# Two-layer S5 and SSD sequence trunk with modulated norms and MLPs

A Trainium2 kernel in Tile, and a series of changes to it. Each change is traced through the code, then its result is given.

The kernel holds 1024 channels as eight 128-partition tiles and 1024 positions as two halves of 512, and runs an S5 block with a GLU, an SSD block, an MLP after each, and a final norm. Weights arrive by DMA in "raw" tiles, and `split` turns them into high and low float32r parts in "whi" and "wlo" tiles, so that `mm3` can build each product from three matmuls in PSUM. Generators such as `s5_uproj` and `s5_main` are stepped in turn, so the order of their `next` calls is the order of the code. Results pass between stages through DRAM scratch such as `K.uscr`, `K.kscr` and `K.gscr`. The framework makes each read wait for the writes that stand before it in the code, and a new tile wait until every access to an earlier tile in its slot is done.

## The inputs

The reference program's inputs, by name, type and shape:

~~~text
x: float32 [1, 1024, 1024]
c: float32 [1, 1024]
ada_w: float32 [2, 1024, 6144]
ada_b: float32 [2, 6144]
norm_mix_g: float32 [2, 1024]
norm_mlp_g: float32 [2, 1024]
mlp_w1: float32 [2, 1024, 4096]
mlp_w2: float32 [2, 4096, 1024]
s5_w_in: float32 [1, 1024, 1024]
s5_lambda_re: float32 [1, 64, 64]
s5_lambda_im: float32 [1, 64, 64]
s5_log_dt: float32 [1, 64]
s5_b_re: float32 [1, 64, 64, 16]
s5_b_im: float32 [1, 64, 64, 16]
s5_c_re: float32 [1, 64, 16, 64]
s5_c_im: float32 [1, 64, 16, 64]
s5_d: float32 [1, 1024]
s5_w_glu: float32 [1, 1024, 2048]
s5_b_glu: float32 [1, 2048]
m2_w_in: float32 [1, 1024, 5152]
m2_conv_w: float32 [1, 4, 3072]
m2_conv_b: float32 [1, 3072]
m2_dt_bias: float32 [1, 32]
m2_a_log: float32 [1, 32]
m2_d: float32 [1, 32]
m2_norm_g: float32 [1, 2048]
m2_w_out: float32 [1, 2048, 1024]
final_norm_g: float32 [1024]
~~~

## The kernel

This version passes the check below. Parts that the changes do not touch are left out, as marked.

~~~python
import math
import struct
from contextlib import ExitStack
from types import SimpleNamespace
import concourse.bass as bass
import concourse.tile as tile
from concourse import mybir
from concourse.masks import make_identity
from concourse._compat import with_exitstack
F32 = mybir.dt.float32
F32R = mybir.dt.float32r
I32 = mybir.dt.int32
AF = mybir.ActivationFunctionType
ALU = mybir.AluOpType
PSUM = bass.MemoryType.PSUM
DRAM = bass.MemoryType.DRAM
P = 128
D = 1024
L = 1024
HT = 512
KT = D // P
EARLY = 5
DOWN = "b11", "t3", "t2", "b22", "t1", "t4", "b21"
UPS = 14
EPS = 1e-5
MAGIC = 12582912.0
TWO_PI = 6.283185
C_ADAB = 0
C_GMIX = 96
C_GMLP = 112
C_GFIN = 128
C_BGLU = 136
C_CONVW = 152
C_CONVB = 248
C_D = 272
C_NG = 288
C_N = 304
def bits(v):
    return struct.unpack("I", struct.pack("f", v))[0]
def unbits(v):
    return struct.unpack("f", struct.pack("I", v))[0]
def half_of(half):
    return slice(half * HT, half * HT + HT)
def blk(i, n=P):
    return slice(i * n, i * n + n)
def psum(K):
    K.turn += 1
    i = K.turn % (6 if K.wide else 4)
    if i >= 4:
        return K.pw.tile([P, 512], F32, tag="pw", name="pd")
    return (K.ps if i < 2 or not K.psb else K.psb).tile([P, 512], F32, tag="ps", name="pd")
def psw(K):
    return K.pw.tile([P, 512], F32, tag="pw", name="pm")
def tmp(K, name):
    return K.tmp.tile([P, 512], F32, tag="t", bufs=6, name=name)
def split(K, hi, lo, src):
    K.nc.scalar.copy(hi, src)
    K.nc.vector.tensor_tensor(lo, src, hi.bitcast(F32), op=ALU.subtract)
def unit(K, src, n=1024):
    return unit_of(K, unit_raw(K, src, n), n)
def unit_raw(K, src, n=1024):
    raw = K.raw.tile([P, 1024], F32, tag="raw", name="raw")[:, 0:n]
    K.nc.sync.dma_start(raw, src)
    return raw
def unit_of(K, raw, n=1024):
    K.wturn = (K.wturn + 1) % len(K.wring)
    wt = K.wring[K.wturn]
    hi = wt.tile([P, 1024], F32R, tag="whi", name="whi")[:, 0:n]
    lo = wt.tile([P, 1024], F32R, tag="wlo", name="wlo")[:, 0:n]
    split(K, hi, lo, raw)
    return hi, lo
def unit_ring(K, *pools):
    K.wring, K.wturn = list(pools), -1
def mm3(K, ps, terms, start=True, stop=True, more=False):
    n = len(terms)
    for i, (wh, wl, xh, xl) in enumerate(terms):
        K.nc.tensor.matmul(ps, wh, xh, start=start and i == 0, stop=False, skip_group_check=more)
        K.nc.tensor.matmul(ps, wh, xl, start=False, stop=False, skip_group_check=more)
        K.nc.tensor.matmul(ps, wl, xh, start=False, stop=stop and i == n - 1, skip_group_check=more)
def project(K, u, h, half, p=None, ks=range(KT)):
    p = p or psum(K)
    wh, wl = u
    terms = [(wh[:, blk(k)], wl[:, blk(k)], *h[k][half]) for k in ks]
    mm3(K, p, terms, ks[0] == 0, ks[-1] == KT - 1)
    return p
def rsqrt(K, y, v):
    V = K.nc.vector
    n = v.shape[1]
    i = K.tmp.tile([P, n], I32, tag="rsi", name="rsi")
    t = K.tmp.tile([P, n], F32, tag="rst", name="rst")
# ... lines 91 to 98 left out
def pss(K):
    return K.pss.tile([P, 512], F32, tag="pss", name="pn")
def spread(K, y, bank=pss):
    pb = bank(K)
    for j in range(4):
        K.nc.tensor.matmul(pb[:, blk(j)], y[:, j:j + 1].to_broadcast([P, P]), K.ident, start=True, stop=True)
    return pb
def rstd_half(K, xs, bank=pss, between=lambda: None):
    nc = K.nc
    ss = tmp(K, "ss")
    for k, xa in enumerate(xs):
        if k == 0:
            nc.scalar.activation(ss, xa, AF.Square)
        else:
            sq = tmp(K, "sq")
            nc.scalar.activation(sq, xa, AF.Square)
            nc.vector.tensor_tensor(ss, ss, sq, op=ALU.add)
    pt = pss(K)
    for j in range(4):
        nc.tensor.matmul(pt[:, j:j + 1], ss[:, blk(j)], K.ones, start=True, stop=True)
    v = K.tmp.tile([P, 4], F32, tag="rsv", name="rsv")
    nc.vector.tensor_scalar(v, pt[:, 0:4], 1.0 / D, EPS, op0=ALU.mult, op1=ALU.add)
    y = K.tmp.tile([P, 4], F32, tag="rsy", name="rsy")
    rsqrt(K, y, v)
    between()
    return spread(K, y, bank)
def rstd_first(K, x):
    nc = K.nc
    pr = [psw(K), psw(K)]
    for k in range(KT):
        for f in range(2):
            sq = tmp(K, "sq")
            nc.scalar.activation(sq, x[k][f], AF.Square)
            nc.tensor.matmul(pr[f][0:1], K.ones, sq, start=k == 0, stop=k == KT - 1)
    pt = columns(K, pr)
    v = K.tmp.tile([P, 8], F32, tag="rfv", name="rfv")
    nc.vector.tensor_scalar(v, pt[:, 0:8], 1.0 / D, EPS, op0=ALU.mult, op1=ALU.add)
    y = K.tmp.tile([P, 8], F32, tag="rfy", name="rfy")
    rsqrt(K, y, v)
    return [spread(K, y[:, f * 4:f * 4 + 4], psw) for f in range(2)]
def norm_steps(K, x, half, each, bank, order):
    nc = K.nc
    ss = K.br.tile([P, HT], F32, tag="ss", name="ss", bufs=1)
    for n, k in enumerate(order):
        if n == 0:
            nc.scalar.activation(ss, x[k][half], AF.Square)
        else:
            sq = tmp(K, "sq")
            nc.scalar.activation(sq, x[k][half], AF.Square)
            nc.vector.tensor_tensor(ss, ss, sq, op=ALU.add)
        yield
    yield
    pt = bank(K)
    for j in range(4):
        nc.tensor.matmul(pt[:, j:j + 1], ss[:, blk(j)], K.ones, start=True, stop=True)
    v = K.tmp.tile([P, 4], F32, tag="rsv", name="rsv")
    nc.vector.tensor_scalar(v, pt[:, 0:4], 1.0 / D, EPS, op0=ALU.mult, op1=ALU.add)
    y = K.tmp.tile([P, 4], F32, tag="rsy", name="rsy")
    rsqrt(K, y, v)
    for _ in range(4):
        yield
    pb = spread(K, y, bank)
    yield
    for k in order:
        each(k, pb)
        yield
def norm_tile(K, x, h, pb, G, sh):
    t = tmp(K, "nt")
    K.nc.vector.scalar_tensor_tensor(t, x, G, pb, op0=ALU.mult, op1=ALU.mult)
    shift_split(K, t, h, sh)
def shift_split(K, t, h, sh):
    hi, lo = h
    K.nc.scalar.activation(hi, t, AF.Identity, bias=sh)
    K.nc.vector.scalar_tensor_tensor(lo, t, sh, hi.bitcast(F32), op0=ALU.add, op1=ALU.subtract)
def h_tile(K, k, half, s, dtype=F32R):
    nm = f"h{k}{half}{'hl'[s]}"
    return K.hp.tile([P, HT], dtype, tag=nm, name=nm)
def h_half(K, h, half):
    for k in range(KT):
        h[k][half] = (h_tile(K, k, half, 0), h_tile(K, k, half, 1))
def h_new():
    return [[None, None] for _ in range(KT)]
def x_tiles(pool, order=range(KT)):
    x = h_new()
    for k in order:
        for f in range(2):
            x[k][f] = pool.tile([P, HT], F32, tag=f"x{k}{f}", name=f"x{k}{f}")
    return x
def x_load(K, x, src, ks=range(KT)):
    for k in ks:
        for f in range(2):
            K.nc.sync.dma_start(x[k][f], src[k, :, half_of(f)])
def together(main, other, ratio):
    for _ in main:
        for _ in range(ratio):
            next(other, None)
def drain(gen):
    for _ in gen:
        pass
def mod_rows(K, pool, c):
    nc = K.nc
    t = K.raw.tile([P, 1024], F32, tag="raw", name="craw")
    nc.sync.dma_start(t, c.to_broadcast([P, D]))
    K.cond = pool.tile([P, D], F32, name="cond")
    nc.scalar.activation(K.cond, t, AF.Tanh, scale=0.5)
    nc.vector.scalar_tensor_tensor(K.cond, K.cond, 1.0, t, op0=ALU.add, op1=ALU.mult)
def mod_setup(K):
    nc = K.nc
    cc, tc = K.tmp.tile([P, 8], F32, tag="cc", name="cc"), K.tmp.tile([P, 8], F32, tag="ct", name="ct")
    nc.scalar.dma_start(cc, K.io.ccol)
    nc.scalar.activation(tc, cc, AF.Tanh, scale=0.5)
    K.condc = K.const.tile([P, 8], F32, name="condc")
    nc.vector.scalar_tensor_tensor(K.condc, tc, 1.0, cc, op0=ALU.add, op1=ALU.mult)
    K.mod = K.const.tile([P, 96], F32, name="mod")
    K.G = K.const.tile([P, 32], F32, name="G")
def mod_block(K, ada, i, j):
    nc = K.nc
    o = i * 48 + j * 8
    acc = K.tmp.tile([P, 8], F32, tag="macc", name="macc")
    for k in range(8):
        mod_dot(K, ada[i, j * 8 + k], acc[:, k:k + 1])
        if k < 7:
            yield
    m = K.mod[:, o:o + 8]
    nc.vector.scalar_tensor_tensor(
        m, acc, 0.5, K.cst[:, C_ADAB + o:C_ADAB + o + 8], op0=ALU.mult, op1=ALU.add
    )
    if j in (1, 4):
        s = i * 2 + (j == 4)
        g0 = (C_GMLP if j == 4 else C_GMIX) + i * 8
        nc.vector.scalar_tensor_tensor(
            K.G[:, s * 8:s * 8 + 8], m, 1.0, K.cst[:, g0:g0 + 8], op0=ALU.add, op1=ALU.mult
        )
    yield
def mod_dot(K, w, acc):
    pool, bufs = (K.adap, K.nada) if K.adap else (K.raw, 4)
    r = pool.tile([P, 1024], F32, tag="ada" if K.adap else "raw", name="ada", bufs=bufs)
    K.nc.sync.dma_start(r, w)
    K.nc.vector.scalar_tensor_tensor(r, r, 1.0, K.cond, op0=ALU.mult, op1=ALU.mult, accum_out=acc)
def columns(K, rows):
    nc = K.nc
    pt = pss(K)
    for f, r in enumerate(rows):
        row = tmp(K, "row")
        nc.scalar.copy(row[0:1], r[0:1])
        for j in range(4):
            o = pt[:, f * 4 + j:f * 4 + j + 1]
            nc.tensor.matmul(o, row[0:1, blk(j)], K.ones[0:1], start=True, stop=True)
    return pt
def mod_first(K, units):
    nc, V, io = K.nc, K.nc.vector, K.io
    def tile():
        return K.adap.tile([P, 1024], F32, tag="ada", name="ada", bufs=K.nada)
    blocks, rows = [], {}
    for j in range(4):
        t = tile().rearrange("p (k c) -> p k c", k=2)
        nc.sync.dma_start(t, io.ada0[2 * j:2 * j + 2, :, 0:HT].rearrange("k p c -> p k c"))
        blocks.append(t)
    gb, gh = [K.tmp.tile([P, 8], F32, tag=t, name=t, bufs=1) for t in ("fgb", "fgh")]
    g0 = K.cst[:, C_GMIX:C_GMIX + 8]
    V.scalar_tensor_tensor(gb, K.cst[:, C_ADAB + 8:C_ADAB + 16], 1.0, g0, op0=ALU.add, op1=ALU.mult)
    V.tensor_scalar(gh, g0, 0.5, None, op0=ALU.mult)
    for i in (8, 9, 10, 11):
        rows[i] = tile()
        nc.sync.dma_start(rows[i], io.ada[0, i])
    units()
    pr = psum(K)
    for k in range(KT):
        nc.tensor.matmul(
            pr[0:1], K.condc[:, k:k + 1], blocks[k // 2][:, k % 2], start=k == 0, stop=k == KT - 1
        )
    pt = columns(K, [pr])
    V.scalar_tensor_tensor(
        K.mod[:, 0:4], pt[:, 0:4], 0.5, K.cst[:, C_ADAB:C_ADAB + 4], op0=ALU.mult, op1=ALU.add
    )
    acc = K.tmp.tile([P, 16], F32, tag="mac0", name="mac0", bufs=1)
    def row(i):
        if i not in rows:
            rows[i] = tile()
            nc.sync.dma_start(rows[i], io.ada[0, i])
        r, a = rows[i], acc[:, i:i + 1]
        V.scalar_tensor_tensor(r, r, 1.0, K.cond, op0=ALU.mult, op1=ALU.mult, accum_out=a)
        if i < 8:
            nc.scalar.activation(
                K.mod[:, i:i + 1], a, AF.Identity, scale=0.5, bias=K.cst[:, C_ADAB + i:C_ADAB + i + 1]
            )
        else:
            k = i - 8
            nc.scalar.activation(
                K.G[:, k:k + 1], a, AF.Identity, scale=gh[:, k:k + 1], bias=gb[:, k:k + 1]
            )
    for k in range(KT):
        if k >= 4:
            row(k)
        row(8 + k)
        yield k
def mod_gate(K, ada, k):
    V = K.nc.vector
    acc = K.tmp.tile([P, 1], F32, tag="mac1", name="mac1")
    mod_dot(K, ada[0, 16 + k], acc)
    m = K.mod[:, 16 + k:17 + k]
    V.scalar_tensor_tensor(m, acc, 0.5, K.cst[:, C_ADAB + 16 + k:C_ADAB + 17 + k], op0=ALU.mult, op1=ALU.add)
    V.tensor_scalar(K.g1h[:, k:k + 1], m, 0.5, None, op0=ALU.mult)
def mods(K, ada, i, js):
    for j in js:
        yield from mod_block(K, ada, i, j)
def modv(K, i, j):
    return K.mod[:, i * 48 + j * 8:i * 48 + j * 8 + 8]
def up_save(K, x, half, save):
    for k in range(KT):
        K.nc.gpsimd.dma_start(save[k, :, half_of(half)], x[k][half])
def up_first(K, x, G, sh, save):
    nc, V = K.nc, K.nc.vector
    h = h_new()
    h_half(K, h, 0)
    up_save(K, x, 0, save)
    pb = rstd_half(K, [x[k][0] for k in range(KT)])
    for k in range(KT):
        t, (hi, lo) = x[k][0], h[k][0]
        V.scalar_tensor_tensor(t, t, G[:, k:k + 1], pb, op0=ALU.mult, op1=ALU.mult)
        nc.scalar.activation(hi, t, AF.Identity, bias=sh[:, k:k + 1])
        V.scalar_tensor_tensor(lo, t, sh[:, k:k + 1], hi.bitcast(F32), op0=ALU.add, op1=ALU.subtract)
    return SimpleNamespace(b11=[h[k][0] for k in range(4)], b21=[h[4 + k][0] for k in range(4)])
def up_second(K, pan, pool, x, G, sh, save):
    nc, V = K.nc, K.nc.vector
    def panel(nm):
        return [
            tuple(pool.tile([P, HT], F32R, tag=f"{nm}{j}{s}", name=f"{nm}{j}{s}") for s in "hl") for j in range(4)
        ]
# ... lines 328 to 331 left out
    dsh = K.tmp.tile([P, 4], F32, tag="dsh", name="dsh")
# ... lines 333 to 362 left out
def of_pair(m):
    i = m // 2 * 4 + m % 2
    return i, i + 2
class Up:
    def __init__(self, K, w1, bscr, sscr, cscr):
        self.K, self.w1, self.bscr, self.sscr, self.cscr = K, w1, bscr, sscr, cscr
    def bank(self, m):
        K = self.K
        return (K.ps if m % 4 < 2 else K.psb).tile([P, 512], F32, tag="ps", name="px")
    def second_bank(self):
        return self.K.pw.tile([P, 512], F32, tag="pw", name="pv")
    def product(self, p, u, o, panel, start):
        w = [a[:, o:o + HT] for a in u]
        mm3(self.K, p, [(w[0][:, blk(j)], w[1][:, blk(j)], *panel[j]) for j in range(4)], start, more=True)
    def held(self, p, name, to=None):
        t = tmp(self.K, name)
        if to is None:
            self.K.nc.scalar.copy(t, p)
        else:
            self.K.nc.vector.tensor_tensor(t, to, p, op=ALU.add)
        return t
    def act(self, t, p=None, on_act=False):
        nc = self.K.nc
        if p is not None:
            nc.vector.tensor_tensor(t, t, p, op=ALU.add)
        if on_act:
            nc.scalar.activation(t, t, AF.Relu)
            nc.scalar.activation(t, t, AF.Square)
        else:
            nc.vector.scalar_tensor_tensor(t, t, 0.0, t, op0=ALU.max, op1=ALU.mult)
        return t
    def put(self, nm, m, t):
        self.K.nc.gpsimd.dma_start(self.bscr[DOWN.index(nm)][m // 2][m % 2], t)
    def minus(self, nm, m, a, b, to=None):
        t = to if to is not None else self.K.to.tile([P, HT], F32, tag="tt", name="tt", bufs=4)
        self.K.nc.vector.tensor_tensor(t, a, b, op=ALU.subtract)
        self.put(nm, m, t)
        return t
    def early(self, m, pan):
        nc = self.K.nc
        u0 = unit(self.K, self.w1[of_pair(m)[0]])
        X, Z = self.bank(m), self.second_bank()
        self.product(X, u0, 0, pan.b11, True)
        s1 = self.held(X, "s1")
        nc.gpsimd.dma_start(self.sscr[m], s1)
        self.product(Z, u0, HT, pan.b21, True)
        nc.gpsimd.dma_start(self.cscr[m], self.act(self.held(Z, "s1z", s1), None, True))
    def sums(self, m, pool, late):
        K, V, g = self.K, self.K.nc.vector, SimpleNamespace(m=m)
        r0, r1 = g.raws = [unit_raw(K, self.w1[i]) for i in of_pair(m)]
        g.u0 = unit_of(K, r0) if late else None
        a22 = pool.tile([P, 1024], F32R, tag="br", name="a22", bufs=2)
        g.a22 = a22[:, 0:HT], a22[:, HT:]
        split(K, *g.a22, r1[:, HT:])
        V.tensor_tensor(r1[:, HT:], r1[:, 0:HT], r1[:, HT:], op=ALU.add)
        V.tensor_tensor(r1[:, 0:HT], r0[:, 0:HT], r1[:, 0:HT], op=ALU.subtract)
        V.tensor_tensor(r0[:, 0:HT], r1[:, HT:], r0[:, 0:HT], op=ALU.subtract)
        V.tensor_tensor(r0[:, HT:], r0[:, HT:], r0[:, 0:HT], op=ALU.subtract)
        return g
    def units(self, g):
        g.u1 = unit_of(self.K, g.raws[0])
        g.u2 = unit_of(self.K, g.raws[1])
# ... lines 425 to 442 left out
    def middle(self, g, pan):
        K, m = self.K, g.m
        if not g.u0:
            g.b12 = self.K.to.tile([P, HT], F32, tag="b12", name="b12", bufs=2)
# ... lines 447 to 454 left out
    def last(self, g, pan):
        self.product(g.X, g.u1, HT, pan.b22, False)
    def finish(self, g):
        K, m = self.K, g.m
        if g.s is None:
            b11 = K.to.tile([P, HT], F32, tag="b12", name="r", bufs=2)
            K.nc.scalar.activation(b11, g.X, AF.Relu)
            self.act(b11)
        else:
            b11 = self.act(g.s, g.X, True)
        self.put("b11", m, b11)
        t1 = self.minus("t1", m, g.b12, b11, g.b12)
        t2 = self.minus("t2", m, g.b22, t1)
        self.minus("t4", m, g.b21, t2)
def mlp_down(K, pool, x, bscr, w2, gate, xscr, mid, extra):
    nc, V = K.nc, K.nc.vector
    held = [h_tile(K, p % 8, 0, p // 8, F32) for p in range(16)]
    A11, A12, A21, A22 = range(4)
    def block(s, a, i):
        return w2[s, i, :, a * 256:a * 256 + 256].rearrange("i p c -> p i c")
    def raw_w(q, s, after):
        if q == 0:
            for j in range(2):
                if after is not None:
                    nc.scalar.copy(held[2 * s + j][:, 0:1], after)
                d = held[2 * s + j].rearrange("p (i c) -> p i c", i=2)
                nc.sync.dma_start(d, block(s, A11, slice(2 * j, 2 * j + 2)))
            return None
        raws = []
        for a in ((A21,), (A22,), (A12,), (A21, A22), (A22,), (A12,))[q - 1]:
            t = K.raw.tile([P, 1024], F32, tag="raw", name="raw")
            if q < 3 and after is not None:
                nc.scalar.copy(t[:, 0:1], after)
            nc.sync.dma_start(t.rearrange("p (i c) -> p i c", i=4), block(s, a, slice(0, 4)))
            raws.append(t)
        return raws
    def raw_b(q, s):
        if q == 0:
            t = K.raw.tile([P, 1024], F32, tag="raw", name="br")
        else:
            t = (K.wz, pool)[s // 2 % 2].tile([P, 1024], F32, tag="br", name="br", bufs=2)
        t = t.rearrange("p (a t) -> p a t", a=2)
        nc.sync.dma_start(t, bscr[q][s].rearrange("a p t -> p a t"))
        return t
    def split_w(q, s, raw):
        wt = K.wring[(K.wturn + 1) % len(K.wring)]
        hd = held[2 * s:2 * s + 2]
        if q == 4:
            V.tensor_tensor(raw[0], raw[0], raw[1], op=ALU.add)
        if q > 2:
            return unit_of(K, raw[0])
        K.wturn = (K.wturn + 1) % len(K.wring)
        hi = wt.tile([P, 1024], F32R, tag="whi", name="whi")
        lo = wt.tile([P, 1024], F32R, tag="wlo", name="wlo")
        for j in range(2):
            c = half_of(j)
            if q == 1:
                V.tensor_tensor(hd[j], hd[j], raw[0][:, c], op=ALU.subtract)
            elif q == 2:
                V.tensor_tensor(hd[j], raw[0][:, c], hd[j], op=ALU.subtract)
            split(K, hi[:, c], lo[:, c], hd[j])
        return hi, lo
    def split_w3(s, raw):
        for j in range(2):
            c = half_of(j)
            V.tensor_tensor(raw[:, c], raw[:, c], held[2 * s + j], op=ALU.subtract)
    def split_b(s, t):
        b = []
        for j in range(2):
            k = (2 * s + j) % 8
            b.append((h_tile(K, k, 1, 0), h_tile(K, k, 1, 1)))
            split(K, *b[j], t[:, j])
        return b
    steps = [(q, s) for q in range(7) for s in range(8)]
    raws, ready = {}, {}
    def load(n, after=None):
        if n < len(steps):
            raws[n] = raw_w(*steps[n], after), raw_b(*steps[n])
    def prepare(n):
        if n < len(steps):
            q, s = steps[n]
            w, b = raws.pop(n)
            if q == 3:
                split_w3(s, w[0])
            ready[n] = split_w(q, s, w), split_b(s, b)
    def evacuate(q, i, p):
        def add(m, f):
            V.scalar_tensor_tensor(x[m][f], p, gate[:, m:m + 1], x[m][f], op0=ALU.mult, op1=ALU.add)
        a, b = 2 * i, 2 * i + 1
        for m, f in (
            ((a, 1),), ((b, 0), (b, 1)), ((b, 1),), ((a, 0),), ((b, 0), (a, 0)), ((b, 1),), ((a, 1),)
        )[q]:
            add(m, f)
    def banks(q):
        if q in (0, 6):
            return [(K.ps if i < 2 else K.psb).tile([P, HT], F32, tag="ps", name="py") for i in range(4)]
        if q in (1, 3, 5):
            return [psw(K) if i < 3 else pss(K) for i in range(4)]
# ... lines 553 to 557 left out
    X = None
    back = [(k, 1) for k in range(0, KT, 2)] + [(k, f) for k in range(1, KT, 2) for f in range(2)]
    back += [(k, 0) for k in range(0, KT, 2)]
    for n, (q, s) in enumerate(steps):
# ... lines 562 to 571 left out
        if s == 0:
            X = X if q == 4 or q == 2 else banks(q)
            if q == 0:
                first = X
            if q in (2, 4):
                X = first
# ... lines 578 to 587 left out
        if q == 4 and s == 7:
            norms = mid(0, lambda K: K.ps.tile([P, 512], F32, tag="ps", name="pn"), range(KT))
# ... lines 590 to 601 left out
    for i in range(4):
        next(norms)
    last = [ready.pop(n + s) for s in range(4)]
    for i in range(4):
        for s, ((wh, wl), b) in enumerate(last):
            for j in range(2):
                c = blk(2 * i + j)
                mm3(K, X[i], [(wh[:, c], wl[:, c], *b[j])], False, s == 3 and j == 1, more=True)
        evacuate(6, i, X[i])
        next(norms)
    drain(norms)
def accumulate(K, us, a, f, m, x, gate, to=None):
    p = psum(K)
    wh, wl = us[m // 2]
    o = (m % 2) * 4
    mm3(K, p, [(wh[:, blk(o + k)], wl[:, blk(o + k)], *a[f, k]) for k in range(4)])
    o = (to or x)[m][f]
    K.nc.vector.scalar_tensor_tensor(o, p, gate[:, m:m + 1], x[m][f], op0=ALU.mult, op1=ALU.add)
def exp_acc(K, pool, x, n, minus_one=False):
    V = K.nc.vector
    def T(nm, dt=F32):
        return pool.tile([P, n], dt, tag=f"ea_{nm}{n}", bufs=1, name=f"ea_{nm}")
# ... lines 624 to 628 left out
    V.scalar_tensor_tensor(r, k, -0.693359375, xc, op0=ALU.mult, op1=ALU.add)
    V.scalar_tensor_tensor(r, k, 2.12194440e-4, r, op0=ALU.mult, op1=ALU.add)
    fact = [1.0 / math.factorial(i) for i in range(9)]
    V.tensor_scalar(p, r, fact[8], None, op0=ALU.mult)
    for i in range(7, 0, -1):
        V.scalar_tensor_tensor(p, p, fact[i], r, op0=ALU.add, op1=ALU.mult)
    V.tensor_scalar(k, k, 127.0, None, op0=ALU.add)
    V.tensor_copy(ki, k)
    V.tensor_scalar(ki, ki, 23, None, op0=ALU.logical_shift_left)
    s = ki.bitcast(F32)
    V.tensor_tensor(p, p, s, op=ALU.mult)
    V.tensor_tensor(e, p, s, op=ALU.add)
    if not minus_one:
        return e
    m1 = T("m1")
    V.scalar_tensor_tensor(m1, s, -1.0, p, op0=ALU.add, op1=ALU.add)
    return e, m1
def sines(K, out, t, turn, bias, u):
    V = K.nc.vector
    V.tensor_scalar(u, t, turn, MAGIC, op0=ALU.add, op1=ALU.add)
    V.scalar_tensor_tensor(u, u, MAGIC, t, op0=ALU.subtract, op1=ALU.subtract)
    K.nc.scalar.activation(out, u, AF.Sin, bias=bias, scale=-TWO_PI)
def s5_tables(K, keep, pool, Lm):
    nc, V, S = K.nc, K.nc.vector, SimpleNamespace()
    def T(nm, n=64):
        return pool.tile([P, n], F32, name=nm, tag=nm, bufs=1)
    def KT_(nm, n=64):
        return keep.tile([P, n], F32, name=nm, tag=nm, bufs=1)
    re, im, ld = Lm[:, 0], Lm[:, 1], Lm[:, 2]
    o = {}
    for nm, top, bot in (("1", 0.25, 0.0), ("2", 0.5, 0.25)):
# ... lines 660 to 684 left out
    mag = pool.tile([P, 64, 9], F32, name="mag", tag="mag", bufs=1)
# ... lines 686 to 693 left out
    it = pool.tile([P, 132], I32, name="iti", tag="iti", bufs=1)
# ... lines 695 to 697 left out
    ph = pool.tile([P, 64, 9], F32, name="ph", tag="ph", bufs=1)
# ... lines 699 to 705 left out
    for nm in "12":
        r = keep.tile([P, 64, 9], F32, name="R" + nm, tag="R" + nm, bufs=1)
        u = pool.tile([P, 64, 9], F32, name="su", tag="su", bufs=1)
# ... lines 709 to 727 left out
    S.q, S.qx = [keep.tile([P, 2, 64], F32, name=nm, tag=nm, bufs=1) for nm in ("q", "qx")]
# ... lines 729 to 739 left out
def s5_front(K, S, pool, outp, m):
    nc, V, io = K.nc, K.nc.vector, K.io
    def TT(o, a, b, op):
        V.tensor_tensor(o, a, b, op=op)
    def T(shape, tag, bufs=1):
        return pool.tile(shape, F32, name=tag, tag=tag, bufs=bufs)
    BC = T([P, 4, 8, 16], "BC", 2)
# ... lines 747 to 755 left out
    def cplx(out, X, Y1, Y2, qs):
        sh = [P, 4, 16, 8]
        t = T(sh, "ct")
        out = out[:, qs]
        TT(out, X[:, 0, qs].unsqueeze(3).to_broadcast(sh), Y1[:, qs].unsqueeze(2).to_broadcast(sh), ALU.mult)
        TT(t, X[:, 1, qs].unsqueeze(3).to_broadcast(sh), Y2[:, qs].unsqueeze(2).to_broadcast(sh), ALU.mult)
        TT(out, out, t, ALU.add)
    R1, R2 = [r[:, gs, :] for r in S.R]
    G = SimpleNamespace()
    G.ET = outp.tile([P, 8, 16, 8], F32, name="ET", tag="ET", bufs=2)
    G.Fa = outp.tile([P, 8, 16, 8], F32, name="Fa", tag="Fa", bufs=3)
# ... lines 767 to 776 left out
    kp = K.raw.tile([P, 1024], F32, tag="raw", name="kp")[0:16].rearrange("p (t g h) -> p t g h", t=8, g=8)
# ... lines 778 to 796 left out
def s5_back(K, S, G, pool, outp, m):
    nc, V = K.nc, K.nc.vector
    def T(shape, tag, bufs=1):
        return pool.tile(shape, F32, name=tag, tag=tag, bufs=bufs)
    def O(shape, tag, bufs=2):
        return outp.tile(shape, F32, name=tag, tag=tag, bufs=bufs)
    M = T([P, 1024], "M")
    nc.gpsimd.dma_start(M, K.kscr[m % 2][:, :, 0:1024].rearrange("h s x -> (h s) x"))
    G.M = O([P, 8, 16, 8], "Mp")
    nc.scalar.copy(G.M, M.rearrange("p (t g h) -> p g h t", t=8, g=8))
    G.Fb = O([P, 8, 16, 8], "Fb")
    nc.gpsimd.dma_start(G.Fb[0:64], G.Fa[64:128])
    nc.gpsimd.dma_start(G.Fb[64:128], G.Fa[0:64])
    G.E = O([P, 8, 192], "E")
    for qd in range(2):
        qs = blk(qd, 4)
        pe = pss(K)
        for g in range(4):
            nc.tensor.transpose(pe[:, blk(g)], G.ET[:, qd * 4 + g].rearrange("p h s -> p (h s)"), K.ident)
        pe3 = pe.rearrange("p (g s) -> p g s", g=4)
        nc.scalar.copy(G.E[:, qs, 0:128], pe3)
        nc.scalar.copy(G.E[:, qs, 128:192], pe3[:, :, 0:64])
    t, u = T([P, 8, 128], "tph"), T([P, 8, 128], "su")
    for g in range(8):
        nc.scalar.activation(t[:, g, :], S.iota[:, 0:128], AF.Identity, scale=S.phi[:, m * 8 + g:m * 8 + g + 1])
    V.tensor_scalar(u, t, MAGIC, None, op0=ALU.add)
    V.scalar_tensor_tensor(u, u, MAGIC, t, op0=ALU.subtract, op1=ALU.subtract)
    nc.scalar.activation(t, u, AF.Abs)
    G.co, G.si = [], []
    for qd in range(2):
        qs = blk(qd, 4)
        co, si = O([P, 4, 128], "co", 3), O([P, 4, 128], "si", 3)
        nc.scalar.activation(si, u[:, qs], AF.Sin, scale=S.nsgn)
        nc.scalar.activation(co, t[:, qs], AF.Sin, scale=-TWO_PI, bias=S.quarter)
        G.co.append(co)
        G.si.append(si)
def s5_uproj(K, h, w, u):
    nc = K.nc
    def put(us, f, p):
        nc.scalar.copy(us[:, :, blk(f, 64)], p.rearrange("p (c s) -> p s c", s=8))
    def new():
        return K.raw.tile([P, 1024], F32, tag="raw", name="us").rearrange("p (s c) -> p s c", s=8)
    p = [psum(K), psum(K)]
    for k in range(KT):
        for i in range(2):
            project(K, u[i], h, 0, p[i], [k])
    both = [new(), new()]
    for i in range(2):
        put(both[i], 0, p[i])
    yield
    for i in range(2):
        put(both[i], 1, project(K, u[i], h, 1))
        nc.scalar.dma_start(K.uscr[i], both[i])
        if i == 0:
            ahead = unit(K, w[2])
        yield
    for m in range(2, KT):
        u = ahead
        if m < KT - 1:
            ahead = unit(K, w[m + 1])
        us = new()
        for f in range(2):
            put(us, f, project(K, u, h, f))
            if f == 0:
                yield
        nc.scalar.dma_start(K.uscr[m], us)
        yield
def s5_main(K, S, G, outp, m):
    nc, V = K.nc, K.nc.vector
    def TT(o, a, b, op):
        V.tensor_tensor(o, a, b, op=op)
    def quad(t):
        return t.rearrange("p (g c) -> p g c", g=4)
    U = outp.tile([P, 8, 128], F32, tag="U", name="U", bufs=2)
    nc.sync.dma_start(U, K.uscr[m].rearrange("(g h) s c -> (h s) g c", h=16))
    for qd in range(2):
        g0 = m * 8 + qd * 4
        qs = blk(qd, 4)
        p1, p2 = psw(K), psw(K)
        for g in range(4):
            gg = qd * 4 + g
            nc.tensor.matmul(p1[:, blk(g)], G.E[:, gg, 0:128], U[:, gg, :], start=True, stop=True)
            nc.tensor.matmul(p2[:, blk(g)], G.E[:, gg, 64:192], U[:, gg, :], start=True, stop=True)
        qa, qb = quad(tmp(K, "qa")), quad(tmp(K, "qb"))
        TT(qa, quad(p1), G.co[qd], ALU.mult)
        TT(qb, quad(p2), G.si[qd], ALU.mult)
        TT(qa, qa, qb, ALU.add)
        for g in range(4):
            V.tensor_tensor_scan(
                qb[:, g, :], S.rho[:, g0 + g:g0 + g + 1].to_broadcast([P, 128]), qa[:, g, :], 0.0,
                op0=ALU.mult, op1=ALU.add,
            )
        r1, r2 = qa, qb
        TT(r1, qb, G.co[qd], ALU.mult)
        TT(r2, qb, G.si[qd], ALU.mult)
        py = psw(K)
        for g in range(4):
            gg = qd * 4 + g
            o = py[:, blk(g)]
            later = py[:, g * P + 1:g * P + P]
            nc.tensor.matmul(o, G.M[:, gg].rearrange("p h t -> p (h t)"), U[:, gg, :], start=True, stop=False)
            for F, r in ((G.Fa, r1), (G.Fb, r2)):
                nc.tensor.matmul(
                    later, F[:, gg].rearrange("p h t -> p (h t)"), r[:, g, 0:127], start=False, stop=F is G.Fb
                )
        gy = tmp(K, "gy")
        nc.scalar.activation(gy, py, AF.Gelu_apprx_tanh)
        nc.scalar.dma_start(K.gscr[m, qs].rearrange("g h t c -> (h t) g c"), quad(gy))
        yield
def s5_gather(K, g, m):
    nc, V = K.nc, K.nc.vector
    t = K.raw.tile([P, 1024], F32, tag="raw", name="gfm").rearrange("p (t c) -> p t c", t=8)
    nc.sync.dma_start(t, K.gscr[m].rearrange("g h t c -> (g h) t c"))
    for f in range(2):
        g[m][f] = (h_tile(K, m, f, 0), h_tile(K, m, f, 1))
        hi, lo = [a.rearrange("p (c t) -> p t c", t=8) for a in g[m][f]]
        src = t[:, :, blk(f, 64)]
        nc.scalar.copy(hi, src)
        V.tensor_tensor(lo, src, hi.bitcast(F32), op=ALU.subtract)
def glu_units(K, w, m):
    return [unit(K, w[i]) for i in (m, 8 + m)]
def glu(K, x, src, g, w, us, begun, ada, mid):
    nc, V = K.nc, K.nc.vector
    bg = K.cst[:, C_BGLU:C_BGLU + 16]
# ... lines 921 to 942 left out
def ssd_setup(K, keep, pool, h):
    nc, V, S, io = K.nc, K.nc.vector, SimpleNamespace(), K.io
    def TT(o, a, b, op):
        V.tensor_tensor(o, a, b, op=op)
    def T(nm, sh=(P, 256), dt=F32):
        return pool.tile(list(sh), dt, name=nm, tag=nm, bufs=1)
    def KP(nm, sh=(P, 256)):
        return keep.tile(list(sh), F32, name=nm, tag=nm, bufs=1)
# ... lines 951 to 1014 left out
def ssd_proj(K, pool, h, g):
    nc, V, io = K.nc, K.nc.vector, K.io
    def start(i):
        cr = pool.tile([P, 3 + L], F32, tag="cr", name="cr", bufs=2)
        acc = pool.tile([P, L], F32, tag="cacc", name="cacc", bufs=2)
        V.memset(cr[:, 0:3], 0.0)
        return i, unit(K, io.w_xbc[i]), cr, acc
    def half(t, f):
        i, u, cr, acc = t
        p = project(K, u, h, f)
        nc.scalar.copy(cr[:, 3 + f * HT:3 + f * HT + HT], p)
        nc.scalar.activation(acc[:, half_of(f)], p, AF.Identity, scale=K.cw[:, i, 3:4], bias=K.cb[:, i:i + 1])
# ... lines 1027 to 1059 left out
def ssd_group(K, S, pool, g):
    nc, V = K.nc, K.nc.vector
    dcol = K.cst[:, C_D:C_D + 16]
    def TT(o, a, b, op):
        V.tensor_tensor(o, a, b, op=op)
    def T(nm, sh, bufs=1):
        return pool.tile(sh, F32, name=nm, tag=nm, bufs=bufs)
# ... lines 1067 to 1145 left out
def ssd_out(K, x, src, gate, x1, mid):
    nc, V = K.nc, K.nc.vector
    ng = K.cst[:, C_NG:C_NG + 16]
    def begin(g):
        if g == 3:
            K.wturn = -1
        us = [unit(K, K.io.w_out[g * 4 + i]) for i in range(4)]
        v = K.tmp.tile([P, 8], F32, tag="ov", name="ov")
        y = K.tmp.tile([P, 8], F32, tag="oy", name="oy")
        V.tensor_scalar(v, K.ssq[:, blk(g, 8)], 1.0 / 512, 4 * EPS, op0=ALU.mult, op1=ALU.add)
        rsqrt(K, y, v)
        return g, us, y, {}
    def rows(t, f):
        g, _, y, _ = t
        pb = spread(K, y[:, f * 4:f * 4 + 4])
        for j in range(4):
            yr = tmp(K, "yr")
            nc.sync.dma_start(yr, K.yscr[g * 4 + j, :, half_of(f)])
            V.scalar_tensor_tensor(yr, yr, ng[:, g * 4 + j:g * 4 + j + 1], pb, op0=ALU.mult, op1=ALU.mult)
            yield j, yr
    def half(t, f, it=None):
        for j, yr in it or rows(t, f):
            t[3][f, j] = (h_tile(K, j, f, 0), h_tile(K, j, f, 1))
            split(K, *t[3][f, j], yr)
# ... lines 1170 to 1193 left out
def trunk(ctx: ExitStack, tc: tile.TileContext, io, out):
    nc = tc.nc
    K = SimpleNamespace(nc=nc, tc=tc, io=io, turn=-1, psb=None, wide=False, adap=None, nada=2, nact=7)
    def perm(name, **kw):
        return ctx.enter_context(tc.tile_pool(name=name, **kw))
# ... lines 1199 to 1206 left out
    def scr(name, shape):
        return dr.tile(shape, F32, name=name)
# ... lines 1209 to 1220 left out
    def right(name, n=1):
        return tc.alloc_tile_pool(name=name, bufs=n, side="right", reuse_waits="tile")
    def banks(name, n):
        return tc.alloc_tile_pool(name=name, bufs=n, space=PSUM, reuse_waits="tile")
    def left(name, n=1):
        return tc.alloc_tile_pool(name=name, bufs=n, reuse_waits="tile")
    def mlp(i, x, xa, up, pan, gate, mid, cond=None, mods=(), gates=()):
# ... lines 1228 to 1230 left out
        for t in ("whi", "wlo"):
            K.wz.tile([P, 1024], F32R, tag=t, name=t, bufs=2)
# ... lines 1233 to 1266 left out
    keep5 = tc.alloc_tile_pool(name="keep5", bufs=1, reuse_waits="tile")
    xp = right("x0")
    x0 = [xp.tile([P, 1024], F32, tag=f"x0{k}", name=f"x0{k}") for k in range(KT)]
    for k in range(KT):
        nc.sync.dma_start(x0[k], io.x[k])
    t5 = right("tab5")
    Lm = t5.tile([P, 3, 64], F32, name="lam", tag="lam", bufs=1)
    nc.scalar.dma_start(Lm, io.lam.rearrange("a p g -> p a g"))
    K.cst = K.const.tile([P, C_N], F32, name="cst")
    nc.scalar.dma_start(K.cst, io.cst)
    mod_setup(K)
    K.ident = K.const.tile([P, P], F32, name="ident")
    make_identity(nc, K.ident)
    K.ones = K.const.tile([P, 1], F32, name="ones")
    nc.vector.memset(K.ones, 1.0)
    K.g1h = K.const.tile([P, 8], F32, name="g1h")
    K.bgh = K.const.tile([P, 8], F32, name="bgh")
    nc.vector.tensor_scalar(K.bgh, K.cst[:, C_BGLU + 8:C_BGLU + 16], 0.5, None, op0=ALU.mult)
    conv = K.const.tile([P, 120], F32, name="conv")
    nc.vector.tensor_scalar(conv, K.cst[:, C_CONVW:C_CONVW + 120], 0.5, None, op0=ALU.mult)
    K.cw = conv[:, 0:96].rearrange("p (i t) -> p i t", t=4)
    K.cb = conv[:, 96:120]
    K.ssq = K.const.tile([P, 32], F32, name="ssq")
    mod_rows(K, xp, io.c)
    x = [[t[:, half_of(f)] for f in range(2)] for t in x0]
    S = s5_tables(K, keep5, t5, Lm)
    K.adap, K.nada = right("md"), 8
    pb = rstd_first(K, x)
    h, u = h_new(), []
    def norm(f, k):
        h[k][f] = (h_tile(K, k, f, 0), h_tile(K, k, f, 1))
        nc.vector.scalar_tensor_tensor(x[k][f], x[k][f], K.G[:, k:k + 1], pb[f], op0=ALU.mult, op1=ALU.mult)
        shift_split(K, x[k][f], h[k][f], K.mod[:, k:k + 1])
    for k in mod_first(K, lambda: u.extend(unit(K, io.s5_w_in[m]) for m in range(2))):
        norm(0, k)
    for k in range(KT):
        norm(1, k)
    K.adap.release()
    K.adap, K.nada = None, 2
    t5.release()
    xp.release()
    gen5 = right("gen5")
    main5 = right("main5")
    g = h_new()
    up = s5_uproj(K, h, io.s5_w_in, u)
    G = {}
    def front(m):
        if m < 8:
            G[m] = s5_front(K, S, gen5, main5, m)
    def back(m):
        if m < 8:
            s5_back(K, S, G[m], gen5, main5, m)
    next(up)
    next(up)
    next(up)
    z = tmp(K, "kz")[:, 0:448]
    nc.vector.memset(z, 0.0)
    for ks in K.kscr:
        before = ks[:, :, 0:896].rearrange("h s (r x) -> (h s) r x", r=2)
        nc.sync.dma_start(before, z.unsqueeze(1).to_broadcast([P, 2, 448]))
    front(0)
    back(0)
    front(1)
    for m in range(8):
        mn = s5_main(K, S, G[m], main5, m)
        next(mn)
        next(up, None)
        drain(mn)
        back(m + 1)
        front(m + 2)
        next(up, None)
        if m == 6:
            us = glu_units(K, io.s5_w_glu, 0)
    K.pss.release()
    K.psb, K.pss = banks("psb", 2), banks("pss", 1)
    for k in range(EARLY):
        s5_gather(K, g, k)
    begun = [[project(K, u, g, f, ks=range(EARLY)) for u in us] for f in range(2)]
    for p in (main5, gen5, keep5):
        p.release()
    K.wy, K.wx = left("wy"), left("wx0", 2)
    unit_ring(K, K.wt, K.wt, K.wx, K.wx, K.wy)
    K.wturn = 1
    us += glu_units(K, io.s5_w_glu, 1)
    for m in range(EARLY, KT):
        s5_gather(K, g, m)
    cond = right("cond")
    mod_rows(K, cond, io.c)
    K.wide = True
    xa = right("xa0")
    x = x_tiles(xa, range(KT - 1, -1, -1))
    mod0 = mods(K, io.ada, 0, (3, 4))
    def entry(i, x, G, sh):
        up = Up(K, io.w1[i], K.bscr[i], K.sscr, K.cscr)
        def mid(f):
            if f == 0:
# ... lines 1363 to 1382 left out
    def mid(x, f, bank, order):
        G, sh = K.G[:, 16:24], modv(K, 1, 0)
        def each(k, pb):
            h1[k][f] = (h_tile(K, k, f, 0), h_tile(K, k, f, 1))
            norm_tile(K, x[k][f], h1[k][f], pb, G[:, k:k + 1], sh[:, k:k + 1])
            nc.gpsimd.dma_start(K.rscr[k, :, half_of(f)], x[k][f])
        return norm_steps(K, x, f, each, bank, order)
# ... lines 1390 to 1404 left out
    S = next(setup)
# ... lines 1406 to 1409 left out
    sp = right("ssd")
    def upto(pr, n):
        for left in pr:
            if left <= n:
                return
# ... lines 1415 to 1450 left out
    def final(x, f, bank, order):
        def each(k, pb):
            t = tmp(K, "ot")
            gf = K.cst[:, C_GFIN + k:C_GFIN + k + 1]
            nc.vector.scalar_tensor_tensor(t, x[k][f], gf, pb, op0=ALU.mult, op1=ALU.mult)
            nc.sync.dma_start(out[k, :, half_of(f)], t)
        return norm_steps(K, x, f, each, bank, order)
# ... lines 1458 to 1460 left out
def layout(i):
    import numpy as np
    def units(w):
        m = w.shape[1] // P
        return w.reshape(KT, P, m, P).transpose(2, 1, 0, 3).reshape(m, P, 1024)
    def pairs(w):
        n = w.shape[0] // 512
        return w.reshape(n, 4, P, 4, 2, P).transpose(0, 3, 2, 4, 1, 5).reshape(n, 4, P, 1024)
    def cols(v):
        return v.reshape(-1, P).T
    def both(a):
        return np.concatenate([a, a], axis=0)
    def states(re, im):
        o = np.stack([both(re.transpose(1, 0, 2)), both(im.transpose(1, 0, 2))], 1)
        return o.reshape(P, 2, 8, 8, 16).transpose(2, 0, 1, 3, 4)
# ... lines 1476 to 1510 left out
def kernel(**inputs):
# ... lines 1512 to 1517 left out
    for name, a in arrays.items():
        setattr(io, name, nc.dram_tensor(f"in_{name}", a.shape, mybir.dt.from_np(a.dtype), kind="ExternalInput").ap())
    out = nc.dram_tensor("out", (KT, P, L), F32, kind="ExternalOutput").ap()
# ... lines 1521 to 1525 left out
~~~

## The check

Each version is built for the chip and then run in the instruction-level simulator with its race detector on. The run must end, and the outputs must be finite and agree with the reference within bounds. A version can fail by a data race (a PSUM bank conflict among them), a semaphore race, a deadlock, NaN or inf, wrong values, a read of memory that it has not written, or a refusal by the build. The simulator fills memory that was never written with NaN and refuses most reads of bytes that still belong to an earlier tile. Tile gives a tile its slot at its first write; tiles of one tag take their slots in the order in which the code first writes them, while other ready work may be reordered; a deadlock over slots is found when the kernel is built.

## Change 1, to the kernel above

~~~diff
--- before.py
+++ after.py
@@ -130,7 +130,7 @@
             sq = tmp(K, "sq")
             nc.scalar.activation(sq, x[k][f], AF.Square)
             nc.tensor.matmul(pr[f][0:1], K.ones, sq, start=k == 0, stop=k == KT - 1)
-    pt = columns(K, pr)
+    pt = columns(K, pr, 8)
     v = K.tmp.tile([P, 8], F32, tag="rfv", name="rfv")
     nc.vector.tensor_scalar(v, pt[:, 0:8], 1.0 / D, EPS, op0=ALU.mult, op1=ALU.add)
     y = K.tmp.tile([P, 8], F32, tag="rfy", name="rfy")
@@ -235,63 +235,44 @@
     r = pool.tile([P, 1024], F32, tag="ada" if K.adap else "raw", name="ada", bufs=bufs)
     K.nc.sync.dma_start(r, w)
     K.nc.vector.scalar_tensor_tensor(r, r, 1.0, K.cond, op0=ALU.mult, op1=ALU.mult, accum_out=acc)
-def columns(K, rows):
+def columns(K, rows, n):
     nc = K.nc
+    row = K.wt.tile([P, 1024], F32, tag="whi", name="row")
+    for f, r in enumerate(rows):
+        nc.scalar.copy(row[0:1, half_of(f)], r[0:1])
     pt = pss(K)
-    for f, r in enumerate(rows):
-        row = tmp(K, "row")
-        nc.scalar.copy(row[0:1], r[0:1])
-        for j in range(4):
-            o = pt[:, f * 4 + j:f * 4 + j + 1]
-            nc.tensor.matmul(o, row[0:1, blk(j)], K.ones[0:1], start=True, stop=True)
+    for j in range(n):
+        nc.tensor.matmul(pt[:, j:j + 1], row[0:1, blk(j)], K.ones[0:1], start=True, stop=True)
     return pt
-def mod_first(K, units):
+def mod_first(K):
     nc, V, io = K.nc, K.nc.vector, K.io
     def tile():
         return K.adap.tile([P, 1024], F32, tag="ada", name="ada", bufs=K.nada)
-    blocks, rows = [], {}
+    blocks, rows = [], []
     for j in range(4):
         t = tile().rearrange("p (k c) -> p k c", k=2)
         nc.sync.dma_start(t, io.ada0[2 * j:2 * j + 2, :, 0:HT].rearrange("k p c -> p k c"))
         blocks.append(t)
-    gb, gh = [K.tmp.tile([P, 8], F32, tag=t, name=t, bufs=1) for t in ("fgb", "fgh")]
-    g0 = K.cst[:, C_GMIX:C_GMIX + 8]
-    V.scalar_tensor_tensor(gb, K.cst[:, C_ADAB + 8:C_ADAB + 16], 1.0, g0, op0=ALU.add, op1=ALU.mult)
-    V.tensor_scalar(gh, g0, 0.5, None, op0=ALU.mult)
-    for i in (8, 9, 10, 11):
-        rows[i] = tile()
-        nc.sync.dma_start(rows[i], io.ada[0, i])
-    units()
+    for i in list(range(4, 16)):
+        t = tile()
+        nc.sync.dma_start(t, io.ada[0, i])
+        rows.append((i, t))
     pr = psum(K)
     for k in range(KT):
         nc.tensor.matmul(
             pr[0:1], K.condc[:, k:k + 1], blocks[k // 2][:, k % 2], start=k == 0, stop=k == KT - 1
         )
-    pt = columns(K, [pr])
+    pt = columns(K, [pr], 4)
+    acc = K.tmp.tile([P, 16], F32, tag="mac0", name="mac0", bufs=1)
+    for i, r in rows:
+        V.scalar_tensor_tensor(r, r, 1.0, K.cond, op0=ALU.mult, op1=ALU.mult, accum_out=acc[:, i:i + 1])
+    for n, (src, a, b) in enumerate(((pt, 0, 4), (acc, 4, 8), (acc, 8, 16))):
+        V.scalar_tensor_tensor(
+            K.mod[:, a:b], src[:, a:b], 0.5, K.cst[:, C_ADAB + a:C_ADAB + b], op0=ALU.mult, op1=ALU.add
+        )
     V.scalar_tensor_tensor(
-        K.mod[:, 0:4], pt[:, 0:4], 0.5, K.cst[:, C_ADAB:C_ADAB + 4], op0=ALU.mult, op1=ALU.add
+        K.G[:, 0:8], K.mod[:, 8:16], 1.0, K.cst[:, C_GMIX:C_GMIX + 8], op0=ALU.add, op1=ALU.mult
     )
-    acc = K.tmp.tile([P, 16], F32, tag="mac0", name="mac0", bufs=1)
-    def row(i):
-        if i not in rows:
-            rows[i] = tile()
-            nc.sync.dma_start(rows[i], io.ada[0, i])
-        r, a = rows[i], acc[:, i:i + 1]
-        V.scalar_tensor_tensor(r, r, 1.0, K.cond, op0=ALU.mult, op1=ALU.mult, accum_out=a)
-        if i < 8:
-            nc.scalar.activation(
-                K.mod[:, i:i + 1], a, AF.Identity, scale=0.5, bias=K.cst[:, C_ADAB + i:C_ADAB + i + 1]
-            )
-        else:
-            k = i - 8
-            nc.scalar.activation(
-                K.G[:, k:k + 1], a, AF.Identity, scale=gh[:, k:k + 1], bias=gb[:, k:k + 1]
-            )
-    for k in range(KT):
-        if k >= 4:
-            row(k)
-        row(8 + k)
-        yield k
 def mod_gate(K, ada, k):
     V = K.nc.vector
     acc = K.tmp.tile([P, 1], F32, tag="mac1", name="mac1")
@@ -830,12 +811,13 @@
         nc.scalar.activation(co, t[:, qs], AF.Sin, scale=-TWO_PI, bias=S.quarter)
         G.co.append(co)
         G.si.append(si)
-def s5_uproj(K, h, w, u):
+def s5_uproj(K, h, w):
     nc = K.nc
     def put(us, f, p):
         nc.scalar.copy(us[:, :, blk(f, 64)], p.rearrange("p (c s) -> p s c", s=8))
     def new():
         return K.raw.tile([P, 1024], F32, tag="raw", name="us").rearrange("p (s c) -> p s c", s=8)
+    u = [unit(K, w[0]), unit(K, w[1])]
     p = [psum(K), psum(K)]
     for k in range(KT):
         for i in range(2):
@@ -1289,26 +1271,24 @@
     K.ssq = K.const.tile([P, 32], F32, name="ssq")
     mod_rows(K, xp, io.c)
     x = [[t[:, half_of(f)] for f in range(2)] for t in x0]
-    S = s5_tables(K, keep5, t5, Lm)
     K.adap, K.nada = right("md"), 8
     pb = rstd_first(K, x)
-    h, u = h_new(), []
-    def norm(f, k):
-        h[k][f] = (h_tile(K, k, f, 0), h_tile(K, k, f, 1))
-        nc.vector.scalar_tensor_tensor(x[k][f], x[k][f], K.G[:, k:k + 1], pb[f], op0=ALU.mult, op1=ALU.mult)
-        shift_split(K, x[k][f], h[k][f], K.mod[:, k:k + 1])
-    for k in mod_first(K, lambda: u.extend(unit(K, io.s5_w_in[m]) for m in range(2))):
-        norm(0, k)
-    for k in range(KT):
-        norm(1, k)
+    mod_first(K)
+    h = h_new()
+    for f in range(2):
+        h_half(K, h, f)
+        for k in range(KT):
+            nc.vector.scalar_tensor_tensor(x[k][f], x[k][f], K.G[:, k:k + 1], pb[f], op0=ALU.mult, op1=ALU.mult)
+            shift_split(K, x[k][f], h[k][f], K.mod[:, k:k + 1])
     K.adap.release()
     K.adap, K.nada = None, 2
+    S = s5_tables(K, keep5, t5, Lm)
     t5.release()
     xp.release()
     gen5 = right("gen5")
     main5 = right("main5")
     g = h_new()
-    up = s5_uproj(K, h, io.s5_w_in, u)
+    up = s5_uproj(K, h, io.s5_w_in)
     G = {}
     def front(m):
         if m < 8:
~~~

The change builds each `columns` row in a "whi" tile of `K.wt`, queues all `ada` loads in `mod_first` before its arithmetic, makes it a plain function, and moves `s5_tables` and the first `s5_w_in` units later. Two things are to be checked: whether sixteen "ada" tiles pass through eight slots without a circular wait, and whether the "whi" row tile always gets a slot in `K.wt`.

`K.adap, K.nada = right("md"), 8` gives tag "ada" eight slots. The code writes four `blocks` first and then rows 4 to 15, sixteen tiles in all. The blocks and rows 4 to 7 fill the slots, so every later load waits for a release. The blocks are read by the eight matmuls into `pr`, which take `K.condc`. Rows 4 to 7 are read by the first four `accum_out` instructions, which take `K.cond`. None of these takes a row from 8 to 15, so each waiting load depends only on work that can finish without it.

`columns` runs in `rstd_first` and then in `mod_first`. The units `w[0]` and `w[1]` are made in the body of `s5_uproj`, which starts at the first `next(up)`, after both. The second row tile therefore needs at most the first one's slot, and that is freed by eight matmuls against `K.ones`. Two copies fill 1024 columns for `n` of 8, and one fills 512 for `n` of 4. `S` is first used by `front(0)`, after the moved `s5_tables`.

Verdict: it passes the check.

Result: the version passed the check.

## Change 2, to the kernel above

~~~diff
--- before.py
+++ after.py
@@ -130,7 +130,7 @@
             sq = tmp(K, "sq")
             nc.scalar.activation(sq, x[k][f], AF.Square)
             nc.tensor.matmul(pr[f][0:1], K.ones, sq, start=k == 0, stop=k == KT - 1)
-    pt = columns(K, pr)
+    pt = columns(K, pr, 8)
     v = K.tmp.tile([P, 8], F32, tag="rfv", name="rfv")
     nc.vector.tensor_scalar(v, pt[:, 0:8], 1.0 / D, EPS, op0=ALU.mult, op1=ALU.add)
     y = K.tmp.tile([P, 8], F32, tag="rfy", name="rfy")
@@ -235,15 +235,14 @@
     r = pool.tile([P, 1024], F32, tag="ada" if K.adap else "raw", name="ada", bufs=bufs)
     K.nc.sync.dma_start(r, w)
     K.nc.vector.scalar_tensor_tensor(r, r, 1.0, K.cond, op0=ALU.mult, op1=ALU.mult, accum_out=acc)
-def columns(K, rows):
+def columns(K, rows, n):
     nc = K.nc
+    row = K.wt.tile([P, 1024], F32, tag="whi", name="row")
+    for f, r in enumerate(rows):
+        nc.scalar.copy(row[0:1, half_of(f)], r[0:1])
     pt = pss(K)
-    for f, r in enumerate(rows):
-        row = tmp(K, "row")
-        nc.scalar.copy(row[0:1], r[0:1])
-        for j in range(4):
-            o = pt[:, f * 4 + j:f * 4 + j + 1]
-            nc.tensor.matmul(o, row[0:1, blk(j)], K.ones[0:1], start=True, stop=True)
+    for j in range(n):
+        nc.tensor.matmul(pt[:, j:j + 1], row[0:1, blk(j)], K.ones[0:1], start=True, stop=True)
     return pt
 def mod_first(K, units):
     nc, V, io = K.nc, K.nc.vector, K.io
@@ -267,7 +266,7 @@
         nc.tensor.matmul(
             pr[0:1], K.condc[:, k:k + 1], blocks[k // 2][:, k % 2], start=k == 0, stop=k == KT - 1
         )
-    pt = columns(K, [pr])
+    pt = columns(K, [pr], 4)
     V.scalar_tensor_tensor(
         K.mod[:, 0:4], pt[:, 0:4], 0.5, K.cst[:, C_ADAB:C_ADAB + 4], op0=ALU.mult, op1=ALU.add
     )
~~~

The change makes `columns` collect its rows in one "whi" tile of `K.wt` instead of "t" tiles of `K.tmp`, with the number of column matmuls passed as `n`. Two things are to be checked: whether the row tile in `mod_first` can get a "whi" slot while both units from `units()` await their reads in `s5_uproj`, and whether the copies write every element of `row` that the matmuls read.

`K.wt` stands twice in `unit_ring(K, K.wt, K.wt, K.wx, K.wx, K.wy)`, like the two-slot `left("wx0", 2)`, so tag "whi" has two slots there. The code first writes that tag in this order: the row of `rstd_first`, `u[0]`, `u[1]`, then the row of `mod_first`. Eight matmuls free the first row. `units()` then leaves both slots with `u[0]` and `u[1]`, whose last readers are the projections in `s5_uproj`.

The second row's copy waits for one of those slots. The four column matmuls wait for the copy, and `K.mod[:, 0:4]` waits for them through `pt`. `norm(0, 0)` passes `K.mod[:, 0:1]` to `shift_split` as the bias that makes `h[0][0]`. The projections of both units need `h[0][0]`, and neither unit is released before they run. The circle is closed with two slots held and a third asked for.

The copies do cover what is read: 1024 columns for `n` of 8 and 512 for `n` of 4. The second row's copy still never gets its slot.

Verdict: it deadlocks.

Result: the version deadlocked.

~~~text
DeadlockException: Deadlock detected!
Tile row_534 (needed by I-535, InstTensorCopy from kernel.py::242) is waiting for a slot of tag 'whi' of pool 'wt' (bufs=2); all of that tag's slots are held by whi_515, whi_521.
If the tiles on a line above must be live at the same time, raise bufs= for their tag or give some of them another tag.
  line 1520, in kernel: with tile.TileContext(nc) as tc:
~~~

## Change 3, on top of change 1

~~~diff
--- before.py
+++ after.py
@@ -464,8 +464,6 @@
         raws = []
         for a in ((A21,), (A22,), (A12,), (A21, A22), (A22,), (A12,))[q - 1]:
             t = K.raw.tile([P, 1024], F32, tag="raw", name="raw")
-            if q < 3 and after is not None:
-                nc.scalar.copy(t[:, 0:1], after)
             nc.sync.dma_start(t.rearrange("p (i c) -> p i c", i=4), block(s, a, slice(0, 4)))
             raws.append(t)
         return raws
@@ -610,9 +608,11 @@
     V.scalar_tensor_tensor(r, k, -0.693359375, xc, op0=ALU.mult, op1=ALU.add)
     V.scalar_tensor_tensor(r, k, 2.12194440e-4, r, op0=ALU.mult, op1=ALU.add)
     fact = [1.0 / math.factorial(i) for i in range(9)]
-    V.tensor_scalar(p, r, fact[8], None, op0=ALU.mult)
-    for i in range(7, 0, -1):
-        V.scalar_tensor_tensor(p, p, fact[i], r, op0=ALU.add, op1=ALU.mult)
+    V.tensor_scalar(p, r, fact[8], fact[7], op0=ALU.mult, op1=ALU.add)
+    for i in range(6, 0, -1):
+        V.tensor_tensor(p, p, r, op=ALU.mult)
+        V.tensor_scalar(p, p, fact[i], None, op0=ALU.add)
+    V.tensor_tensor(p, p, r, op=ALU.mult)
     V.tensor_scalar(k, k, 127.0, None, op0=ALU.add)
     V.tensor_copy(ki, k)
     V.tensor_scalar(ki, ki, 23, None, op0=ALU.logical_shift_left)
~~~

The change drops the one-column copy of `after` into `raw` tiles in `raw_w`, and rewrites the polynomial of `exp_acc` with separate multiplies and adds. Two things are to be checked: whether the loads into `raw` tiles remain correctly ordered and fully written without that copy, and whether the new sequence in `exp_acc` leaves in `p` the same polynomial, final factor `r` included.

The dropped instruction wrote column 0 of `t` for `q` of 1 and 2, when `after` was given. The `dma_start` that follows writes `t` as four runs of 256 columns, all 1024, so no element depended on the copy for its value. The DMA now makes the first write, at the same place among the "raw" tiles, so slots pass in the same order. What disappears is the load's wait on `after`; no wait is added. The reads of `raw[0]` in `split_w` still stand after the load in the code and wait for it.

The earlier polynomial began with `r*fact[8]` and applied `(p + fact[i]) * r` for `i` from 7 to 1. The new first instruction gives `r*fact[8] + fact[7]`. Six trips, `i` from 6 to 1, multiply by `r` and add `fact[i]`, and the closing `tensor_tensor` multiplies by `r`. Both nest to `r*(fact[1] + r*(fact[2] + ... + r*fact[8]))`, with eight factors of `r` on the top term. The additions and multiplications keep their order, so `p` enters the scaling by `s` as the same polynomial.

Verdict: it passes the check.

Result: the version passed the check.

## Change 4, on top of change 1

~~~diff
--- before.py
+++ after.py
@@ -1298,7 +1298,6 @@
             s5_back(K, S, G[m], gen5, main5, m)
     next(up)
     next(up)
-    next(up)
     z = tmp(K, "kz")[:, 0:448]
     nc.vector.memset(z, 0.0)
     for ks in K.kscr:
@@ -1306,6 +1305,8 @@
         nc.sync.dma_start(before, z.unsqueeze(1).to_broadcast([P, 2, 448]))
     front(0)
     back(0)
+    next(up)
+    next(up)
     front(1)
     for m in range(8):
         mn = s5_main(K, S, G[m], main5, m)
~~~

The change runs two steps of `up` before `front(0)` instead of three, and two more between `back(0)` and `front(1)`. Two things are to be checked: whether "raw" slots suffice for `kp` in `s5_front` while `us` tiles of `s5_uproj` are partly filled across its yields, and whether each `K.uscr[m]` is wholly written in the code before `s5_main` reads it.

Tag "raw" has four slots, as `(K.raw, 4)` in `mod_dot` shows. Two steps write it for the loads of `w[0]` and `w[1]`, `both[0]`, `both[1]` and the load of `w[2]`. At `front(0)` only `both[1]` is half filled. The three loads are freed by their splits and `both[0]` by its DMA, all already in the code, so `kp` finds a slot. Steps 3 and 4 send out `both[1]`, load `w[3]` and half fill the tile of unit 2. At `front(1)` that tile and the first `kp` hold at most two slots, which leaves two. In the main loop the `next(up)` before each `front(m + 2)`, up to `front(7)`, completes the open tile.

`K.uscr[0]` is written in step 2, and `K.uscr[m]` for `m` from 1 in step 2m+1, each after both `put` calls have filled columns 0 to 63 and 64 to 127. Four steps precede the main loop and each trip adds two, so `s5_main` reads after 4+2m `next` calls: 4 against 2 for `m` of 0, and 18 against 15 for `m` of 7. Every read follows its whole write.

Verdict: it passes the check.

Result: the version passed the check.
